# A change to a kernel

A Trainium2 kernel in Tile. Each change is traced through the code before it is run; then its result is given, and at the end why.

## The inputs

From the reference program:

~~~python
D_MODEL = 2048
BATCH = 1
SEQ = 512
DEPTH = 1
HEAD_DIM = 128
D_ATTN = D_MODEL // 2
N_ATTN_HEADS = D_ATTN // HEAD_DIM
D_GMLP = D_MODEL - D_ATTN
N_GMLP_HEADS = D_GMLP // HEAD_DIM
D_MIX = D_ATTN + D_GMLP
CHUNK = 128
Q_BLOCK = 128
D_FF = 4 * D_MODEL
D_IN_PROJ = 3 * D_ATTN + N_ATTN_HEADS + 2 * D_GMLP
EPS = 1e-6
kernel_name = "hymba_fox_gmlp_hybrid_block"
_first_inputs = setup_inputs
_narrow_inputs = setup_inputs
~~~

The reference program's inputs, by name, type and shape:

~~~text
x: float32 [1, 512, 2048]
norm_mix_g: float32 [1, 2048]
w_in: float32 [1, 2048, 5128]
b_f: float32 [1, 8]
gmlp_ln_g: float32 [1, 1024]
gmlp_ln_b: float32 [1, 1024]
w_s: float32 [1, 8, 128, 128]
b_s: float32 [1, 8, 128]
attn_out_g: float32 [1, 1024]
gmlp_out_g: float32 [1, 1024]
w_out: float32 [1, 2048, 2048]
norm_ffn_g: float32 [1, 2048]
w_ff1: float32 [1, 2048, 8192]
w_ff2: float32 [1, 8192, 2048]
norm_final_g: float32 [2048]
~~~

## The kernel

This version passes the check below. Parts that the changes do not touch are left out, as marked.

~~~python
# ... lines 1 to 4 stand in the diff
from concourse._compat import with_exitstack
F32 = mybir.dt.float32
F32R = mybir.dt.float32r
BF16 = mybir.dt.bfloat16
AF = mybir.ActivationFunctionType
ALU = mybir.AluOpType
AX = mybir.AxisListType
PE = mybir.EngineType.PE
P = 128
D = 2048
S = 512
NT = S // P
KT = D // P
DA = 1024
H = 8
DFF = 8192
NU = DFF // 512
EPS = 1e-6
GELU_C = math.sqrt(2.0 / math.pi)
GELU_B = 0.044715
MASKED = -1.0e30
G_MIX, G_OUT, G_FFN, B_S, B_F, G_LAST = 0, 16, 32, 48, 56, 57
AHEAD = 3
@with_exitstack
# ... lines 29 to 40 stand in the diff
    def s8(name, dtype=F32):
        return s8_pool.tile([P, 4, 512], dtype, tag="s8", name=name)
    def t2(name, dtype=F32):
        return t2_pool.tile([P, 512], dtype, tag="t2", name=name)
    def mm(name):
        return ps_mm.tile([P, 512], F32, tag="mm", name=name)
    def ax(name, which=0):
        return ps_ax.tile([P, 512], F32, tag=f"ax{which}", name=name)
    def f(ap):
        return ap.bitcast(F32)
    warm = t2("warm").bitcast(BF16)[:, 0:512]
    nc.vector.memset(warm, 0.0)
    nc.scalar.copy(sm.tile([P, 1], F32, tag="r", name="act_warm"), warm[:, 0:1])
    ident = const.tile([P, P], F32, name="ident")
    make_identity(nc, ident)
    ones_r = const.tile([P, P], F32R, name="ones_r")
    nc.gpsimd.memset(f(ones_r), 1.0)
    neg_half = const.tile([P, 1], F32, name="neg_half")
    nc.gpsimd.memset(neg_half, -0.5)
    one_col = const.tile([P, 1], F32, name="one_col")
    nc.gpsimd.memset(one_col, 1.0)
    mask = const.tile([P, P], F32, name="mask")
    nc.gpsimd.memset(mask, 0.0)
    nc.gpsimd.affine_select(out=mask, in_=mask, pattern=[[-1, P]], compare_op=ALU.is_ge,
                            fill=MASKED, base=0, channel_multiplier=1)
    cols = const.tile([P, 73], F32, name="cols")
    pwarm = ax("pwarm")
    for _ in range(12):
        nc.tensor.matmul(pwarm, lhsT=warm[:, 0:P], rhs=warm, start=True, stop=True)
    xh = [xs_pool.tile([P, 512], F32R, tag="xs", name=f"xh{k}") for k in range(KT)]
    xl = [xs_pool.tile([P, 512], F32R, tag="xs", name=f"xl{k}") for k in range(KT)]
    ss1 = const.tile([P, 512], F32, tag="ssum", name="ss1")
    xr = [s8(f"xr{c}") for c in range(4)]
    nc.scalar.dma_start(out=cols, in_=cols_in)
    def load_x(k, n, eng=None):
        (eng or nc.sync).dma_start(out=xr[k // 4][:, k % 4:k % 4 + n, :], in_=xT[k:k + n].rearrange("k p c -> p k c"))
    def split_x(k):
        t = xr[k // 4][:, k % 4, :]
        nc.scalar.copy(xh[k], t)
        nc.vector.tensor_tensor(xl[k], t, f(xh[k]), ALU.subtract)
    def square_x(k):
        t = xr[k // 4][:, k % 4, :]
        if k == 0:
            nc.scalar.activation(ss1, t, AF.Square)
        else:
            nc.scalar.activation(t, t, AF.Square)
            nc.gpsimd.tensor_tensor(ss1, ss1, t, ALU.add)
    def inv_root(dst, src, n, m, eps=EPS):
        nc.vector.tensor_scalar(dst, src, 1.0 / n, eps, ALU.mult, ALU.add)
        nc.gpsimd.tensor_tensor(dst, dst, neg_half[:, 0:1].broadcast_to([P, m]), ALU.pow)
    def sum_inv_root(r, ss, n, name):
        pr = ax(f"pr_{name}", 1)
        for tb in range(NT):
            nc.tensor.matmul(pr[:, tb:tb + 1], lhsT=ss[:, tb * P:(tb + 1) * P], rhs=one_col,
                             start=True, stop=True)
        inv_root(r, pr[:, 0:NT], n, NT)
    def spread_parts(r, name):
        dg, dh, dl = t2(f"dg_{name}"), t2(f"dh_{name}", F32R), t2(f"dl_{name}", F32R)
        for tb in range(NT):
            nc.vector.tensor_scalar(dg[:, tb * P:(tb + 1) * P], ident, r[:, tb:tb + 1], None, ALU.mult)
        nc.scalar.copy(dh, dg)
        nc.vector.tensor_tensor(dl, dg, f(dh), ALU.subtract)
        return dh, dl
    def spread(dst, dh, dl, name):
        pb = ax(f"pb_{name}", 1)
        nc.tensor.matmul(pb, lhsT=ones_r, rhs=dh, start=True, stop=False)
        nc.tensor.matmul(pb, lhsT=ones_r, rhs=dl, start=False, stop=True)
        nc.vector.tensor_copy(dst, pb)
    def mm3(ps, ah, al, bh, bl, start, stop):
        nc.tensor.matmul(ps, lhsT=ah, rhs=bh, start=start, stop=False)
        nc.tensor.matmul(ps, lhsT=ah, rhs=bl, start=False, stop=False)
        nc.tensor.matmul(ps, lhsT=al, rhs=bh, start=False, stop=stop)
    def split_w(raw, gcol, name, pool, tags):
        wh = pool.tile([P, 512], F32R, tag=tags[0], name=f"wh_{name}")
        wl = pool.tile([P, 512], F32R, tag=tags[1], name=f"wl_{name}")
        if gcol is None:
            nc.scalar.copy(wh, raw)
            nc.vector.tensor_tensor(wl, raw, f(wh), ALU.subtract)
        else:
            g = cols[:, gcol:gcol + 1]
            nc.scalar.activation(wh, raw, AF.Copy, scale=g)
            nc.vector.scalar_tensor_tensor(wl, raw, g, f(wh), ALU.mult, ALU.subtract)
        return wh, wl
    def load_pair(src, name, parts=1):
        raw = raw_pool.tile([P, 2, 512], F32, tag="raw", name=f"raw_{name}")
        flat = raw.rearrange("p a b -> p (a b)")
        for i in range(parts):
            c = slice(i * 1024 // parts, (i + 1) * 1024 // parts)
            nc.sync.dma_start(out=flat[:, c], in_=src[:, c])
        return raw
    units = []
    def unit(name, src, piece, nk, gcol, act, feature_major, done, pre=None, split=None, post=None):
        units.append(dict(name=name, src=src, piece=piece, nk=nk, gcol=gcol, act=act,
                          feature_major=feature_major, done=done, pre=pre, split=split,
                          post=post))
    tasks = []
    def start_task(gen, wait=1):
        tasks.append([wait, gen])
    def tick():
        for t in list(tasks):
            t[0] -= 1
            if t[0] <= 0:
                try:
                    t[0] = next(t[1])
                except StopIteration:
                    tasks.remove(t)
    def run_units():
        steps = [(u, k) for u in units for k in range(u["nk"])]
        ready, raws = {}, {}
        def prepare(i):
            u, k = steps[i]
            if u["pre"]:
                u["pre"](k)
            if k % 2 == 0:
                raws[0] = load_pair(u["src"][u["piece"] + k // 2], f"{u['name']}_{k}", 2 if u["pre"] and i == 0 else 1)
            if u["split"]:
                u["split"](k)
            ready[i] = split_w(raws[0][:, k % 2, :], None if u["gcol"] is None else u["gcol"] + k,
                               f"{u['name']}_{k}", w_pool, ("wh", "wl"))
            if u["post"]:
                u["post"](k)
        n = 0
        for i, (u, k) in enumerate(steps):
            while n < len(steps) and n <= i + AHEAD:
                prepare(n)
                n += 1
            if k == 0:
                u["ps"] = [mm(f"ps_{u['name']}_{m}") for m in range(4)]
            wh, wl = ready.pop(i)
            ah, al = u["act"](k)
            for m in range(4):
                c = slice(m * P, (m + 1) * P)
                first, last = k == 0, k == u["nk"] - 1
                if u["feature_major"]:
                    mm3(u["ps"][m], wh[:, c], wl[:, c], ah, al, first, last)
                else:
                    mm3(u["ps"][m], ah[:, c], al[:, c], wh, wl, first, last)
            if k == u["nk"] - 1:
                u["done"](u["ps"])
            tick()
        units.clear()
    def xact(k):
        return xh[k], xl[k]
    r1 = const.tile([P, NT], F32, name="r1")
    rB = const.tile([P, 512], F32, tag="rB", name="rB")
    def norm1_task():
        sum_inv_root(r1, ss1, D, "mix")
        parts = spread_parts(r1, "mix")
        yield 2
        spread(rB, *parts, "mix")
    v_half = {}
    def v_done(half):
        def done(ps):
            vh, vl = s8(f"vh{half}", F32R), s8(f"vl{half}", F32R)
            for tb in range(NT):
                r = r1[:, tb:tb + 1]
                nc.scalar.activation(vh[:, tb, :], ps[tb], AF.Copy, scale=r)
                nc.vector.scalar_tensor_tensor(vl[:, tb, :], ps[tb], r, f(vh[:, tb, :]), ALU.mult, ALU.subtract)
            v_half[half] = (vh, vl)
            if half == 0:
                gates()
        return done
    nFr = const.tile([P, 512], F32R, tag="nF", name="nFr")
    nFq = const.tile([P, NT, H], F32, name="nFq")
    gate = {}
    def gates_load():
        wf = t2("wf")[:, 0:P].rearrange("p (k c) -> p k c", c=H)
        nc.sync.dma_start(out=wf, in_=wf_in)
        gate["wf"], gate["wf2"] = wf, s8("wf2", F32R)
        nc.gpsimd.memset(gate["wf2"].bitcast(F32), 0.0)
        nc.gpsimd.memset(nFr.bitcast(F32), 0.0)
    def gates_prepare():
        wf_g = t2("wf_g")[:, 0:P].rearrange("p (k c) -> p k c", c=H)
        nc.vector.tensor_tensor(wf_g, gate["wf"], cols[:, 0:KT].unsqueeze(2).broadcast_to([P, KT, H]), ALU.mult)
        wf2_v = gate["wf2"].rearrange("p a b -> p (a b)").rearrange("p (k c) -> p k c", c=P)
        nc.scalar.copy(wf2_v[:, :, 0:H], wf_g)
        nc.vector.tensor_tensor(wf2_v[:, :, 32:32 + H], wf_g, f(wf2_v[:, :, 0:H]), ALU.subtract)
        gate["w"] = wf2_v
    def gates():
        pz = ax("pz")
        for k in range(KT):
            nc.tensor.matmul(pz, lhsT=gate["w"][:, k, :], rhs=xh[k], start=(k == 0), stop=False)
            nc.tensor.matmul(pz, lhsT=gate["w"][:, k, :], rhs=xl[k], start=False, stop=(k == KT - 1))
        start_task(gates_task(pz))
    def gates_task(pz):
        zf = t2("zf")
        nc.vector.tensor_copy(zf, pz)
        dup = t2("dup")[:, 0:P]
        nc.gpsimd.memset(dup, 0.0)
        for a in (0, 32):
            nc.vector.tensor_copy(dup[0:64, a:a + H], ident[0:64, 0:H])
            nc.vector.tensor_tensor(dup[0:64, a:a + H], dup[0:64, a:a + H], ident[0:64, 32:32 + H], ALU.add)
# ... lines 233 to 253 left out
        for tb in range(NT):
# ... lines 255 to 260 left out
    def qk_done(u):
        def done(ps):
            qkh, qkl = s8(f"qkh{u}", F32R), s8(f"qkl{u}", F32R)
            for m in range(4):
                t = t2(f"qkt{u}_{m}")
                nc.vector.scalar_tensor_tensor(t, ps[m], 1.0 / math.sqrt(128.0) if m < 2 else 1.0, rB,
                                               ALU.mult, ALU.mult)
                nc.scalar.copy(qkh[:, m, :], t)
                nc.vector.tensor_tensor(qkl[:, m, :], t, f(qkh[:, m, :]), ALU.subtract)
            qk[u] = (qkh, qkl)
            heads.append(2 * u)
            heads.append(2 * u + 1)
# ... lines 273 to 281 left out
    def head_task(h):
# ... lines 283 to 290 left out
        nFk, nFm = t2(f"nFk{h}"), t2(f"nFm{h}")
        nc.scalar.copy(nFk, pB)
        nc.vector.tensor_tensor(nFm.rearrange("p (t c) -> p t c", c=P), pB.rearrange("p (t c) -> p t c", c=P),
                                mask.unsqueeze(1).broadcast_to([P, NT, P]), ALU.add)
        p = {}
        def scores(qb):
            n = (qb + 1) * P
            q = slice(qb * P, n)
            pS = ax(f"pS{h}_{qb}")
            mm3(pS[:, 0:n], qkh[:, i, q], qkl[:, i, q], qkh[:, 2 + i, 0:n], qkl[:, 2 + i, 0:n], True, True)
            p[qb] = t2(f"p{h}_{qb}")
            mx = sm.tile([P, 2], F32, tag="mx", name=f"mx{h}_{qb}")
            m = mx[:, 0:1]
            if qb:
                nc.vector.tensor_tensor_reduce(p[qb][:, 0:qb * P], pS[:, 0:qb * P], nFk[:, 0:qb * P], 1.0, -3.0e38,
                                               ALU.add, ALU.max, accum_out=m)
            nc.vector.tensor_tensor_reduce(p[qb][:, q], pS[:, q], nFm[:, q], 1.0, m if qb else -3.0e38,
                                           ALU.add, ALU.max, accum_out=mx[:, 1:2])
            nFc = nFq[:, qb, h:h + 1]
            nc.vector.tensor_scalar(m, mx[:, 1:2], nFc, None, ALU.subtract)
            nc.vector.tensor_scalar(m, m, -1.0, nFc, ALU.mult, ALU.subtract)
            rs = sm.tile([P, 1], F32, tag="rs", name=f"rs{h}_{qb}")
            nc.scalar.activation(p[qb][:, 0:n], p[qb][:, 0:n], AF.Exp, bias=m, accum_out=rs)
            nc.vector.reciprocal(rs, rs)
            nc.vector.tensor_scalar(p[qb][:, 0:n], p[qb][:, 0:n], rs, None, ALU.mult)
        def transposes(qb):
            q = slice(qb * P, (qb + 1) * P)
            pT = ax(f"pT{h}_{qb}", 1)
            for kb in range(qb + 1):
                nc.tensor.transpose(pT[:, kb * P:(kb + 1) * P], p[qb][:, kb * P:(kb + 1) * P], ident)
            pTv = pT.rearrange("p (k c) -> p k c", c=P)[:, 0:qb + 1, :]
            nc.scalar.copy(pth[:, 0:qb + 1, q], pTv)
            nc.vector.tensor_tensor(ptl[:, 0:qb + 1, q], pTv, f(pth[:, 0:qb + 1, q]), ALU.subtract)
        scores(0)
        yield 1
        scores(1)
        yield 1
        scores(2)
        yield 1
        pth, ptl = s8(f"pth{h}", F32R), s8(f"ptl{h}", F32R)
        transposes(0)
        scores(3)
        yield 1
        transposes(1)
        yield 1
        transposes(2)
        yield 1
        transposes(3)
        yield 3
        vh, vl = v_half[h // 4]
        pO = ax(f"pO{h}", 1)
        for kb in range(NT):
            c = slice(kb * P, S)
            mm3(pO[:, c], vh[:, kb, hc], vl[:, kb, hc], pth[:, kb, c], ptl[:, kb, c], kb == 0, kb == NT - 1)
        if h % 4 == 0:
            attnT[h // 4] = s8(f"attnT{h // 4}")
        a = attnT[h // 4][:, h % 4, :]
        nc.scalar.copy(a, pO)
        if h == 0:
            attnT["ss"] = const.tile([P, 512], F32, tag="ssum", name="ssa")
            nc.gpsimd.tensor_tensor(attnT["ss"], a, a, ALU.mult)
        else:
            sq = t2(f"sqa{h}")
            nc.gpsimd.tensor_tensor(sq, a, a, ALU.mult)
            nc.gpsimd.tensor_tensor(attnT["ss"], attnT["ss"], sq, ALU.add)
        if h == H - 1:
            yield 3
            r = sm.tile([P, NT], F32, tag="rt", name="rt_attn")
            sum_inv_root(r, attnT["ss"], DA, "attn")
            parts = spread_parts(r, "attn")
            yield 5
            spread(rA, *parts, "attn")
    def attn_split_task():
        for c in range(2):
            attn_h[c], attn_l[c] = s8(f"ah{c}", F32R), s8(f"al{c}", F32R)
            for j in range(4):
                nc.scalar.copy(attn_h[c][:, j, :], attnT[c][:, j, :])
                nc.vector.tensor_tensor(attn_l[c][:, j, :], attnT[c][:, j, :], f(attn_h[c][:, j, :]), ALU.subtract)
                yield 1
    def gelu_take(ps, dst):
        for tb in range(NT):
            nc.scalar.activation(dst[:, tb, :], ps[tb], AF.Copy, scale=r1[:, tb:tb + 1])
    def gelu_twice(z, name):
        w = t2(f"w{name}")
        nc.scalar.activation(w, z, AF.Square)
        nc.vector.scalar_tensor_tensor(w, w, 1.0 / GELU_B, z, ALU.add, ALU.mult)
        nc.scalar.activation(w, w, AF.Tanh, scale=GELU_C * GELU_B)
        nc.vector.scalar_tensor_tensor(z, w, 1.0, z, ALU.add, ALU.mult)
    gv, gvh, gvl = {}, {}, {}
    bn = const.tile([P, NT, 2, 6], F32, name="bn")
    mv = const.tile([P, NT, 2], F32, name="mv")
    rstd = const.tile([P, NT], F32, name="rstd")
    gate_w = {}
    def spatial_weight(h):
        ws = sm.tile([P, P], F32, tag="sel", name=f"ws{h}", bufs=2)
        wsh = sm.tile([P, P], F32R, tag="wsh", name=f"wsh{h}", bufs=2)
        wsl = sm.tile([P, P], F32R, tag="wsl", name=f"wsl{h}", bufs=2)
# ... lines 388 to 390 left out
        nc.scalar.copy(wsh, ws)
        nc.vector.tensor_tensor(wsl, ws, f(wsh), ALU.subtract)
        gate_w[h] = wsh, wsl
    def zv_done(c):
        def done(ps):
            gv[c] = s8(f"gv{c}")
            gelu_take(ps, gv[c])
            start_task(zv_task(c))
        return done
    def zv_task(c):
        if c == 0:
            gate_w["ln"] = s8("ln")
            nc.scalar.dma_start(out=gate_w["ln"], in_=ln_in.broadcast_to([P, 4, 512]))
        for tb in range(NT):
            gelu_twice(gv[c][:, tb, :], f"zv{c}_{tb}")
            nc.vector.bn_stats(bn[:, tb, c, :], gv[c][:, tb, :])
            yield 1
# ... lines 408 to 410 left out
        for tb in range(NT):
            nc.vector.bn_aggr(mv[:, tb, :], bn[:, tb, :, :].rearrange("p a b -> p (a b)"))
        inv_root(rstd.unsqueeze(2), mv[:, :, 1:2], 1.0, NT, 4.0 * EPS)
        yield 1
        for cc in range(2):
            gvh[cc], gvl[cc] = s8(f"gvh{cc}", F32R), s8(f"gvl{cc}", F32R)
            for tb in range(NT):
                g = gv[cc][:, tb, :]
                nc.vector.scalar_tensor_tensor(g, g, mv[:, tb, 0:1], ln[:, cc, :], ALU.subtract, ALU.mult)
                nc.vector.scalar_tensor_tensor(g, g, rstd[:, tb:tb + 1], ln[:, 2 + cc, :], ALU.mult, ALU.add)
                nc.scalar.copy(gvh[cc][:, tb, :], g)
                nc.vector.tensor_tensor(gvl[cc][:, tb, :], g, f(gvh[cc][:, tb, :]), ALU.subtract)
                yield 1
    ssg = const.tile([P, NT, 2], F32, name="ssg")
    rg = const.tile([P, NT], F32, name="rg")
    rG = const.tile([P, 512], F32, tag="rB", name="rG")
    gm_h, gm_l = [None] * 2, [None] * 2
    def zu_done(c):
        def done(ps):
            u = s8(f"u{c}")
            gelu_take(ps, u)
            start_task(mix_task(c, u))
        return done
    def mix_task(c, u):
        def mix(j):
            h = 4 * c + j
            hc = slice(j * P, (j + 1) * P)
            pm = ax(f"pm{h}").rearrange("p (t c) -> p t c", c=P)
            wsh, wsl = gate_w[h]
            mm3(pm, wsh, wsl, gvh[c][:, :, hc], gvl[c][:, :, hc], True, True)
            nc.vector.scalar_tensor_tensor(u[:, :, hc], pm, cols[:, B_S + h:B_S + h + 1], u[:, :, hc],
                                           ALU.add, ALU.mult)
        def turn(j):
            if j == 0:
                gm_h[c], gm_l[c] = s8(f"gh{c}", F32R), s8(f"gl{c}", F32R)
            pg = ax(f"pg{c}_{j}", 1 - j % 2)
            for tb in range(NT):
                nc.tensor.transpose(pg[:, tb * P:(tb + 1) * P], u[:, tb, j * P:(j + 1) * P], ident)
            nc.scalar.copy(gm_h[c][:, j, :], pg)
            nc.vector.tensor_tensor(gm_l[c][:, j, :], pg, f(gm_h[c][:, j, :]), ALU.subtract)
        for tb in range(NT):
            gelu_twice(u[:, tb, :], f"zu{c}_{tb}")
            spatial_weight(4 * c + tb) if tb < 2 else None
            yield 1
        yield 2
        mix(0)
        spatial_weight(4 * c + 2)
        yield 1
        mix(1)
        spatial_weight(4 * c + 3)
        yield 2
        mix(2)
        yield 1
        mix(3)
        turn(0)
        if c == 0:
            start_task(attn_split_task())
        yield 2
        turn(1)
        yield 1
        turn(2)
        for tb in range(NT):
            nc.scalar.activation(t2(f"sqg{c}_{tb}"), u[:, tb, :], AF.Square, accum_out=ssg[:, tb, c:c + 1])
        if c == 1:
            nc.vector.tensor_reduce(rg, ssg, axis=AX.X, op=ALU.add)
            inv_root(rg, rg, DA, NT, 4.0 * EPS)
            parts = spread_parts(rg, "gm")
        yield 1
        turn(3)
        if c == 1:
            yield 4
# ... lines 482 to 488 stand in the diff
            if c != 2:
                oa[c] = s8(f"oa{c}")
            for m in range(4):
                k = 4 * c + m
                o = part[k] = t2(f"part{k}") if c == 2 else oa[c][:, m, :]
                nc.vector.tensor_tensor(o, ps[m], rA, ALU.mult)
                nc.gpsimd.tensor_tensor(o, o, f(xh[k]), ALU.add)
                nc.gpsimd.tensor_tensor(o, o, f(xl[k]), ALU.add)
        return done
    def g_done(c):
        def done(ps):
            if c == 2:
                oa[c] = s8(f"oa{c}")
# ... lines 502 to 613 stand in the diff
            load_x(1, 1, nc.scalar)
        elif k % 2 == 0:
            load_x(k, 2)
    def first_post(k):
        square_x(k)
        if k == 4:
            gates_load()
        if k == 12:
            gates_prepare()
        if k == KT - 1:
            start_task(norm1_task(), AHEAD)
    def in_unit(i, name, feature_major, done, *hooks):
        unit(name, win, 8 * i, KT, G_MIX, xact, feature_major, done, *hooks)
    in_unit(0, "v0", False, v_done(0), first_load, split_x, first_post)
    in_unit(1, "qk0", True, qk_done(0))
    in_unit(2, "qk1", True, qk_done(1))
    in_unit(3, "v1", False, v_done(1))
    in_unit(4, "qk2", True, qk_done(2))
    in_unit(5, "qk3", True, qk_done(3))
    in_unit(6, "zv0", False, zv_done(0))
    in_unit(7, "zv1", False, zv_done(1))
    in_unit(8, "zu0", False, zu_done(0))
    in_unit(9, "zu1", False, zu_done(1))
    def a_unit(c):
        unit(f"oa{c}", wout, 8 * c, 8, G_OUT,
             lambda k: (attn_h[k // 4][:, k % 4, :], attn_l[k // 4][:, k % 4, :]), True, a_done(c))
    def g_unit(c):
        unit(f"og{c}", wout, 8 * c + 4, 8, G_OUT + 8,
             lambda k: (gm_h[k // 4][:, k % 4, :], gm_l[k // 4][:, k % 4, :]), True, g_done(c))
    a_unit(0)
    a_unit(1)
    g_unit(0)
    g_unit(1)
    a_unit(2)
    a_unit(3)
# ... lines 649 to 669 stand in the diff
def kernel(**inputs):
    import numpy as _np
    import concourse.bacc as _bacc
    import concourse.tile as _tile
    from concourse import mybir as _mybir
    from concourse.bass_utils import run_bass_kernel_spmd as _run
    a = {k: _np.asarray(v) for k, v in inputs.items()}
    w_in = a["w_in"][0]
    z0 = 3 * DA + H
    order = [w_in[:, 2 * DA:2 * DA + 512]]
    for u in range(4):
        if u == 2:
            order.append(w_in[:, 2 * DA + 512:3 * DA])
        order += [w_in[:, 256 * u:256 * (u + 1)], w_in[:, DA + 256 * u:DA + 256 * (u + 1)]]
    order += [w_in[:, z0 + DA:z0 + 2 * DA], w_in[:, z0:z0 + DA]]
    columns = [a["norm_mix_g"][0], a["attn_out_g"][0], a["gmlp_out_g"][0], a["norm_ffn_g"][0], a["b_s"][0].reshape(-1)]
    forget = _np.zeros((1, P), a["b_f"].dtype)
    forget[0, 0:H] = forget[0, 32:32 + H] = a["b_f"][0]
    laid = {
        "xT": a["x"][0].T.reshape(KT, P, S),
        "win": _pieces(_np, _np.concatenate(order, axis=1)),
        "wf": w_in[:, 3 * DA:z0].reshape(KT, P, H).transpose(1, 0, 2),
        "wout": _pieces(_np, a["w_out"][0]),
        "w1": _pieces(_np, a["w_ff1"][0]),
        "w2": a["w_ff2"][0].reshape(NU, 2, 2, P, 4, 512).transpose(0, 4, 1, 3, 2, 5).reshape(-1, P, 1024),
        "cols": _np.concatenate([_np.concatenate(columns).reshape(56, P), forget, a["norm_final_g"].reshape(KT, P)]).T,
# ... lines 696 to 704 left out
    args.append(nc.dram_tensor("out_0_dram", (D, S), F32, kind="ExternalOutput").ap())
# ... lines 706 to 708 left out
    return _np.ascontiguousarray(r.results[0]["out_0_dram"].T).reshape(1, S, D)
~~~

## The check

Each version is built for the chip and then run in the instruction-level simulator with its race detector on. The run must end, and the outputs must be finite and agree with the reference within bounds. A version can fail by a data race, a semaphore race, a deadlock, NaN or inf, wrong values, a read of memory that it has not written, or a refusal by the build. The simulator fills memory that was never written with NaN and refuses most reads of bytes that still belong to an earlier tile. Tile gives a tile its slot at its first write; tiles of one tag take their slots in the order in which the code first writes them, while other ready work may be reordered; a deadlock over slots is found when the kernel is built.

## Change 1, to the kernel above

~~~diff
--- before.py
+++ after.py
@@ -1,4 +1,5 @@
 import math
+from contextlib import ExitStack
 import concourse.bass as bass
 from concourse import mybir
 from concourse.masks import make_identity
@@ -29,12 +30,16 @@
 def hybrid_block(ctx, tc, xT, win, wf_in, wout, w1, w2, cols_in, ln_in, ws_in, out):
     nc = tc.nc
     const = ctx.enter_context(tc.tile_pool(name="const", bufs=1))
-    xs_pool = ctx.enter_context(tc.tile_pool(name="xs_pool", bufs=32))
+    sm = ctx.enter_context(tc.tile_pool(name="sm", bufs=4))
     raw_pool = ctx.enter_context(tc.tile_pool(name="raw_pool", bufs=4))
-    w_pool = ctx.enter_context(tc.tile_pool(name="w_pool", bufs=4))
-    s8_pool = ctx.enter_context(tc.tile_pool(name="s8_pool", bufs=10))
-    t2_pool = ctx.enter_context(tc.tile_pool(name="t2_pool", bufs=8))
-    sm = ctx.enter_context(tc.tile_pool(name="sm", bufs=4))
+    dram = ctx.enter_context(tc.tile_pool(name="dram", bufs=1, space=bass.MemoryType.DRAM))
+    early = ExitStack()
+    def early_pool(name, bufs):
+        return early.enter_context(tc.tile_pool(name=name, bufs=bufs, reuse_waits="tile"))
+    w_pool = early_pool("w_pool", 4)
+    xs_pool = early_pool("xs_pool", 32)
+    s8_pool = early_pool("s8_pool", 10)
+    t2_pool = early_pool("t2_pool", 8)
     ps_mm = ctx.enter_context(tc.tile_pool(name="ps_mm", bufs=6, space=bass.MemoryType.PSUM))
     ps_ax = ctx.enter_context(tc.tile_pool(name="ps_ax", bufs=1, space=bass.MemoryType.PSUM))
     ctx.enter_context(tc.manual_schedule(engines={PE}))
@@ -482,7 +487,6 @@
             spread(rG, *parts, "gm")
     oa = {}
     ffn = {}
-    rF = const.tile([P, 512], F32, tag="rB", name="rF")
     part = {}
     def a_done(c):
         def done(ps):
@@ -502,112 +506,283 @@
             for m in range(4):
                 k = 4 * c + m
                 o, t = oa[c][:, m, :], t2(f"x2_{k}")
+                g = cols[:, G_FFN + k:G_FFN + k + 1]
                 nc.vector.tensor_tensor(t, ps[m], rG, ALU.mult)
                 nc.vector.tensor_tensor(o, part[k], t, ALU.add)
-                nc.scalar.copy(xh[k], o)
-                nc.vector.tensor_tensor(xl[k], o, f(xh[k]), ALU.subtract)
+                nc.scalar.activation(xh[k], o, AF.Copy, scale=g)
+                nc.vector.scalar_tensor_tensor(xl[k], o, g, f(xh[k]), ALU.mult, ALU.subtract)
                 if k == 0:
                     ffn["ss"] = const.tile([P, 512], F32, tag="ssum", name="ssf")
                     nc.scalar.activation(ffn["ss"], o, AF.Square)
                 else:
                     nc.scalar.activation(t, o, AF.Square)
                     nc.gpsimd.tensor_tensor(ffn["ss"], ffn["ss"], t, ALU.add)
+            start_task(turn_x2(c), 6)
             if c == 3:
                 start_task(norm2_task(), 6)
         return done
+    r2 = const.tile([P, NT], F32, name="r2")
+    x2d = [dram.tile([P, NT, 512], F32, name=f"x2d{c}") for c in range(4)]
+    def turn_x2(c):
+        xt = s8(f"x2t{c}")
+        for m in range(4):
+            pt = ax(f"px{c}_{m}", m % 2)
+            for tb in range(NT):
+                nc.tensor.transpose(pt[:, tb * P:(tb + 1) * P], oa[c][:, m, tb * P:(tb + 1) * P], ident)
+            nc.scalar.copy(xt[:, :, m * P:(m + 1) * P], pt.rearrange("p (t c) -> p t c", c=P))
+            yield 2
+        nc.sync.dma_start(out=x2d[c], in_=xt)
     def norm2_task():
         r = sm.tile([P, NT], F32, tag="rt", name="rt_ffn")
         sum_inv_root(r, ffn["ss"], D, "ffn")
-        parts = spread_parts(r, "ffn")
-        yield 4
-        spread(rF, *parts, "ffn")
-    sq2 = {}
+        nc.vector.tensor_tensor(r2, r, r, ALU.mult)
+        yield 1
+    NF = 7
+    A11, A12, A22, S1, S2, S3, S4 = range(NF)
+    fac = [dram.tile([NF, P, 1024], F32, name=f"fac{u}") for u in range(NU)]
     def f1_done(u):
         def done(ps):
-            sh, sl = s8(f"sh{u}", F32R), s8(f"sl{u}", F32R)
+            sq = s8(f"sq{u}")
             for m in range(4):
-                a = t2(f"a{u}_{m}")
-                nc.vector.scalar_tensor_tensor(a, ps[m], 0.0, rF, ALU.max, ALU.mult)
-                nc.scalar.activation(a, a, AF.Square)
-                nc.scalar.copy(sh[:, m, :], a)
-                nc.vector.tensor_tensor(sl[:, m, :], a, f(sh[:, m, :]), ALU.subtract)
-            sq2[u] = (sh, sl)
+                nc.scalar.activation(sq[:, m, :], ps[m], AF.Relu)
+                nc.scalar.activation(sq[:, m, :], sq[:, m, :], AF.Square)
+            start_task(factors_task(u, sq))
         return done
-    def f2_done(fb):
-        def done(ps):
-            for m in range(4):
-                a = oa[fb][:, m, :]
-                nc.vector.tensor_tensor(a, a, ps[m], ALU.add)
-        return done
-    def s_act(u):
-        return lambda k: (sq2[u][0][:, k, :], sq2[u][1][:, k, :])
-    def last_unit():
-        sh, sl = sq2[NU - 1]
-        n = S // 2
-        sums = const.tile([P, 512], F32, tag="ssum", name="ssl")
-        for half in range(2):
-            c = slice(half * n, (half + 1) * n)
-            ss, sq = sums[:, c], None
-            for fb in range(4):
-                for m in range(4):
-                    a, mc = oa[fb][:, m, c], slice(m * P, (m + 1) * P)
-                    ps = mm(f"psl_{half}_{fb}_{m}")[:, 0:n]
-                    for k in range(4):
-                        wh, wl = last_w[fb, k]
-                        mm3(ps, wh[:, mc], wl[:, mc], sh[:, k, c], sl[:, k, c], k == 0, k == 3)
-                    nc.vector.tensor_tensor(a, a, ps, ALU.add)
-                    if sq is not None:
-                        nc.vector.tensor_tensor(ss, ss, sq, ALU.add)
-                    if fb == 0 and m == 0:
-                        nc.scalar.activation(ss, a, AF.Square)
-                    else:
-                        sq = t2(f"sql{half}_{fb}_{m}")[:, 0:n]
-                        nc.scalar.activation(sq, a, AF.Square)
-                    g = cols[:, G_LAST + 4 * fb + m:G_LAST + 4 * fb + m + 1]
-                    nc.scalar.activation(a, a, AF.Copy, scale=g)
-                    tick()
-            start_task(last_norm(half, (ss, sq), c, n), 3)
+    def factors_task(u, sq):
+        def v(t):
+            return t.rearrange("p (j c) -> p j c", j=2)
+        a11, a21 = sq[:, 0:2, 0:256], sq[:, 0:2, 256:512]
+        a12, a22 = sq[:, 2:4, 0:256], sq[:, 2:4, 256:512]
+        s = s8(f"s{u}")
+        s1, s2, s3, s4 = (v(s[:, i, :]) for i in range(4))
+        form = [a11, a12, a22, s1, s2, s3, s4]
+        def put(i, n):
+            t = s8(f"fc{u}_{i}", F32R)
+            for k in range(n):
+                h, l = v(t[:, 2 * k, :]), v(t[:, 2 * k + 1, :])
+                nc.scalar.copy(h, form[i + k])
+                nc.vector.tensor_tensor(l, form[i + k], f(h), ALU.subtract)
+            nc.sync.dma_start(out=fac[u][i:i + n].rearrange("i p c -> p i c"),
+                              in_=f(t)[:, 0:2 * n, :].rearrange("p (i a) c -> p i (a c)", i=n))
+        nc.gpsimd.tensor_tensor(s1, a21, a22, ALU.add)
+        nc.gpsimd.tensor_tensor(s3, a11, a21, ALU.subtract)
+        yield 2
+        put(A11, 2)
+        yield 2
+        nc.gpsimd.tensor_tensor(s2, s1, a11, ALU.subtract)
+        nc.gpsimd.tensor_tensor(s4, a12, s2, ALU.subtract)
+        put(A22, 2)
+        yield 3
+        put(S2, 2)
+        yield 2
+        put(S4, 1)
+    def second_product():
+        def pool(name, bufs):
+            return ctx.enter_context(tc.tile_pool(name=name, bufs=bufs, reuse_waits="tile"))
+        acc_pool = pool("acc_pool", 1)
+        s_pool = pool("s_pool", 4)
+        y_pool = pool("y_pool", 6)
+        f_pool = pool("f_pool", NF)
+        raw2 = pool("raw2", 4)
+        tmp_pool = pool("tmp_pool", 1)
+        w2_pool = pool("w2_pool", 3)
+        acc = {(th, q): acc_pool.tile([P, 2, 512], F32, name=f"acc{th}{q}") for th in range(2) for q in range(4)}
+        NK = NU // 2
+        LAST = NK - 1
+        P1, P2, P3, P4, P5, P6, P7 = range(1, 8)
+        left = {P1: A11, P2: A12, P3: S4, P4: A22, P5: S1, P6: S2, P7: S3}
+        usual = (P1, P2, P6, P5, P7, P3, P4)
+        final = (P1, P2, P5, P6, P3, P7, P4)
+        units2 = [(kc, n) for kc in range(NK) for n in range(2)]
+        def order_of(x):
+            return final if units2[x] == (LAST, 1) else usual
+        groups = [(x, p, h) for x in range(len(units2)) for p in order_of(x) for h in range(2)]
+        raws, facs, ready = {}, {}, {}
+        def load(x, b, h):
+            if x >= len(units2):
+                return
+            kc, n = units2[x]
+            t = (raw_pool if h == 0 else raw2).tile([P, 2, 512], F32, tag="raw", name=f"raw{x}_{b}_{h}")
+            row, col = divmod(b, 2)
+            nc.sync.dma_start(out=t.rearrange("p a b -> p (a b)"), in_=w2[((2 * kc + h) * 4 + 2 * n + col) * 2 + row])
+            raws[x, b, h] = t.rearrange("p a b -> p (a b)")
+        B11, B12, B21, B22 = range(4)
+        def load_factor(kc, p):
+            if kc >= NK:
+                return
+            t = f_pool.tile([P, 2, 1024], F32R, tag="fac", name=f"fac{kc}_{p}")
+            for h in range(2):
+                nc.sync.dma_start(out=f(t)[:, h, :], in_=fac[2 * kc + h][left[p]])
+            facs[kc, p] = t
+        def prepare(i):
+            x, p, h = groups[i]
+            def raw(b):
+                return raws[x, b, h]
+            if (p == P6 and order_of(x) is usual) or (p == P5 and order_of(x) is final):
+                t2t = tmp_pool.tile([P, 1024], F32, tag=f"tmp{h}", name=f"tmp{x}_{h}")
+                nc.vector.tensor_tensor(raw(B11), raw(B12), raw(B11), ALU.subtract)
+                nc.vector.tensor_tensor(t2t, raw(B22), raw(B11), ALU.subtract)
+                raws[x, "t2", h] = t2t
+                nc.gpsimd.tensor_tensor(raw(B12), raw(B22), raw(B12), ALU.subtract)
+            src = {P1: B11, P2: B21, P3: B22, P4: B21, P5: B11, P6: "t2", P7: B12}[p]
+            if p == P4:
+                pass
+            s = raws[x, src, h]
+            wh = w2_pool.tile([P, 1024], F32R, tag="wh", name=f"wh{x}_{p}_{h}")
+            wl = w2_pool.tile([P, 1024], F32R, tag="wl", name=f"wl{x}_{p}_{h}")
+            nc.scalar.copy(wh, s)
+            nc.vector.tensor_tensor(wl, s, f(wh), ALU.subtract)
+            if p == P6:
+                nc.vector.tensor_tensor(raw(B21), raw(B21), raws[x, "t2", h], ALU.subtract)
+            ready[i] = wh, wl
+            freed = {P5: B11, P7: B12, P3: B22, P4: B21}.get(p)
+            if freed is not None:
+                nxt = {P5: B11, P7: B21, P3: B12, P4: B22}[p]
+                load(x + 1, nxt, h)
+        def take(bank, how):
+            for t in range(2):
+                how(t, bank[t])
+        def add_ps(c):
+            def how(t, ps):
+                nc.vector.tensor_tensor(acc[c][:, t, :], acc[c][:, t, :], ps, ALU.add)
+            return how
+        def keep(name):
+            s = s_pool.tile([P, 2, 512], F32, tag="s", name=name)
+            def how(t, ps):
+                nc.scalar.copy(s[:, t, :], ps)
+            return s, how
+        def add_kept(c, s, first, bank):
+            if first:
+                for t in range(2):
+                    nc.vector.tensor_tensor(acc[c][:, t, :], s[:, t, :], bank[t], ALU.add)
+            else:
+                take(bank, add_ps(c))
+                nc.gpsimd.tensor_tensor(acc[c], acc[c], s, ALU.add)
+        sums = const.tile([P, NT, 4], F32, name="sums")
+        rl = const.tile([P, NT], F32, name="rl")
+        def load_x2(th, q):
+            t = y_pool.tile([P, 2, 512], F32, tag="y", name=f"x2l{th}{q}")
+            nc.sync.dma_start(out=t, in_=x2d[q][:, 2 * th:2 * th + 2, :])
+            return t
+        def settle(th, q, x2l):
+            a = acc[th, q]
+            for t in range(2):
+                tb = 2 * th + t
+                nc.vector.scalar_tensor_tensor(a[:, t, :], a[:, t, :], r2[:, tb:tb + 1], x2l[:, t, :],
+                                               ALU.mult, ALU.add)
+                nc.scalar.activation(x2l[:, t, :], a[:, t, :], AF.Square, accum_out=sums[:, tb, q:q + 1])
+        def finish(th):
+            tbs = slice(2 * th, 2 * th + 2)
+            r = rl[:, tbs]
+            nc.vector.tensor_reduce(r, sums[:, tbs, :], axis=AX.X, op=ALU.add)
+            inv_root(r, r, D, 2)
+            for q in range(4):
+                for t in range(2):
+                    e = nc.vector if t == 0 else nc.gpsimd
+                    e.tensor_scalar(acc[th, q][:, t, :], acc[th, q][:, t, :], rl[:, 2 * th + t:2 * th + t + 1], None, ALU.mult)
+            yield 3
+            for q in range(4):
+                y = y_pool.tile([P, 4, 256], F32, tag="y", name=f"y{th}{q}")
+                for jj in range(2):
+                    ps = mm(f"pt{th}{q}{jj}")
+                    for j in range(2):
+                        for t in range(2):
+                            c = 2 * jj + j
+                            nc.tensor.transpose(ps[:, j * 256 + t * P:j * 256 + (t + 1) * P],
+                                                acc[th, q][:, t, c * P:(c + 1) * P], ident)
+                    for j in range(2):
+                        k = 4 * q + 2 * jj + j
+                        g = cols[:, G_LAST + k:G_LAST + k + 1]
+                        d = y[:, 2 * jj + j, :]
+                        if j:
+                            nc.vector.tensor_scalar(d, ps[:, 256:512], g, None, ALU.mult)
+                        else:
+                            nc.scalar.activation(d, ps[:, 0:256], AF.Copy, scale=g)
+                nc.sync.dma_start(out=out[q * 512:(q + 1) * 512, th * 256:(th + 1) * 256].rearrange("(m p) c -> p m c", p=P),
+                                  in_=y)
+                if q == 1:
+                    yield 1
+        banks, kept = {}, {}
+        def evacuate(x, p):
+            kc, n = units2[x]
+            first, end = kc == 0, kc == LAST
+            o = order_of(x)
+            name = f"{x}_{p}"
+            lo, hi = 2 * n, 2 * n + 1
+            X, Y, Z = banks["X"], banks.get("Y"), banks.get("Z")
+            def done(c):
+                if end:
+                    settle(*c, x2_for[c])
+            if p == P1:
+                kept[1], how = keep(f"k1_{x}")
+                take(X, how)
+                if end:
+                    for c in ((0, lo), (0, hi), (1, hi), (1, lo)):
+                        x2_for[c] = load_x2(*c)
+            elif p == P2:
+                add_kept((0, lo), kept[1], first, Y)
+                done((0, lo))
+            elif p == P6:
+                kept[2], how = keep(f"k2_{x}")
+                take(X, how)
+            elif p == P5:
+                kept[5], how = keep(f"k5_{x}")
+                take(Z, how)
+            elif p == P7:
+                add_kept((1, hi), kept[5], first, X)
+                if o is final:
+                    take(X, add_ps((1, lo)))
+                done((1, hi))
+            elif p == P3:
+                add_kept((0, hi), kept[2], first, Z)
+                done((0, hi))
+                if o is final:
+                    start_task(finish(0), 1)
+            elif p == P4:
+                b = banks["W"] if o is final else X
+                if first:
+                    take(b, lambda t, ps: nc.scalar.copy(acc[1, lo][:, t, :], ps))
+                else:
+                    take(b, add_ps((1, lo)))
+                done((1, lo))
+                if o is final:
+                    start_task(finish(1), 1)
+        x2_for = {}
+        for p in usual:
+            load_factor(0, p)
+            if p in (P1, P2, P6, P5):
+                for h in range(2):
+                    load(0, {P1: B11, P2: B21, P6: B12, P5: B22}[p], h)
+        n_ready = 0
+        for i, (x, p, h) in enumerate(groups):
+            while n_ready < len(groups) and n_ready <= i + 2:
+                prepare(n_ready)
+                n_ready += 1
+            kc, n = units2[x]
+            chain = {P1: "X", P6: "X", P7: "X", P4: "X", P2: "Y", P5: "Z", P3: "Z"}[p]
+            new = p in (P1, P2, P5)
+            if p == P4 and order_of(x) is final:
+                chain, new = "W", True
+            if h == 0 and new:
+                banks[chain] = [mm(f"b{chain}{x}_{t}") for t in range(2)]
+            wh, wl = ready.pop(i)
+            a = facs[kc, p]
+            for j in range(2):
+                for t in range(2):
+                    c = slice(j * 256 + t * P, j * 256 + (t + 1) * P)
+                    ah, al = a[:, h, c], a[:, h, 512 + j * 256 + t * P:512 + j * 256 + (t + 1) * P]
+                    bh, bl = wh[:, j * 512:(j + 1) * 512], wl[:, j * 512:(j + 1) * 512]
+                    start, stop = new and h == 0 and j == 0, h == 1 and j == 1
+                    for w, (l, r) in enumerate(((ah, bh), (ah, bl), (al, bh))):
+                        nc.tensor.matmul(banks[chain][t], lhsT=l, rhs=r, start=start and w == 0,
+                                         stop=stop and w == 2, skip_group_check=True)
+            if h == 1:
+                evacuate(x, p)
+                if n == 1:
+                    load_factor(kc + 1, p)
+            tick()
         while tasks:
             tick()
-    def last_norm(half, squares, c, n):
-        nt = n // P
-        pr = ax(f"pr_last{half}", 0)
-        for j in range(nt):
-            for i, ss in enumerate(squares):
-                nc.tensor.matmul(pr[:, j:j + 1], lhsT=ss[:, j * P:(j + 1) * P], rhs=one_col,
-                                 start=(i == 0), stop=(i == 1))
-        r = sm.tile([P, NT], F32, tag="rt", name=f"rt_last{half}")[:, 0:nt]
-        inv_root(r, pr[:, 0:nt], D, nt)
-        dg = t2(f"dg_last{half}")[:, 0:n]
-        for j in range(nt):
-            nc.vector.tensor_scalar(dg[:, j * P:(j + 1) * P], ident, r[:, j:j + 1], None, ALU.mult)
-        yield 3
-        pb = ax(f"pb_last{half}", 1)[:, 0:n]
-        nc.tensor.matmul(pb, lhsT=f(ones_r), rhs=dg, start=True, stop=True)
-        rT = t2(f"rT{half}")[:, 0:n]
-        nc.scalar.copy(rT, pb)
-        for fb in range(4):
-            split = 3 if half else 2
-            for e, ms in ((nc.vector, slice(0, split)), (nc.gpsimd, slice(split, 4))):
-                a = oa[fb][:, ms, c]
-                row = pb if half and e is nc.vector else rT
-                e.tensor_tensor(a, a, row.unsqueeze(1).broadcast_to([P, ms.stop - ms.start, n]), ALU.mult)
-            parts = 2 if half and fb == 3 else 1
-            for i in range(parts):
-                w = 4 // parts
-                rows = slice(fb * 512 + i * w * P, fb * 512 + (i + 1) * w * P)
-                nc.sync.dma_start(out=out[rows, c].rearrange("(m p) c -> p m c", p=P),
-                                  in_=oa[fb][:, i * w:(i + 1) * w, c])
-            yield 2
-    last_w = {}
-    def last_weights_task():
-        for kp in range(2):
-            for fb in range(4):
-                raw = load_pair(w2[((NU - 1) * 4 + fb) * 2 + kp], f"last{fb}_{kp}")
-                for kk in range(2):
-                    last_w[fb, 2 * kp + kk] = split_w(raw[:, kk, :], None, f"last{fb}_{2 * kp + kk}",
-                                                      xs_pool, ("xs", "xs"))
-                yield 1
     def first_load(k):
         if k == 0:
             load_x(0, 1)
@@ -649,21 +824,15 @@
     g_unit(2)
     g_unit(3)
     def f1_unit(u):
-        unit(f"f{u}", w1, 8 * u, KT, G_FFN, xact, True, f1_done(u))
-    def f2_unit(u):
-        for fb in range(4):
-            unit(f"g{u}_{fb}", w2, (4 * u + fb) * 2, 4, None, s_act(u), True, f2_done(fb))
-    f1_unit(0)
-    for u in range(1, NU):
+        unit(f"f{u}", w1, 8 * u, KT, None, xact, True, f1_done(u))
+    for u in range(NU):
         f1_unit(u)
-        if u < NU - 1:
-            f2_unit(u - 1)
     start_task(attention_task())
     run_units()
-    start_task(last_weights_task())
-    f2_unit(NU - 2)
-    run_units()
-    last_unit()
+    while tasks:
+        tick()
+    early.close()
+    second_product()
 def _pieces(np, w):
     k, c = w.shape
     return w.reshape(k // 256, 2, P, c // 512, 512).transpose(3, 0, 2, 1, 4).reshape(-1, P, 1024)
~~~

### Trace

1. Diff in order.
 - Pools: `sm` moves; `dram` pool added; `w_pool`, `xs_pool`, `s8_pool` (still 10), `t2_pool` go in an `early` stack.
 - `rF` is removed.
 - `g_done`: `xh`/`xl` now carry `g`; `start_task(turn_x2(c), 6)` is added.
 - `turn_x2`: new s8 tile `x2t{c}`, PSUM tags `ax0`/`ax1`, DRAM `x2d`.
 - `norm2_task` writes `r2`.
 - `f1_done`/`factors_task`: s8 tiles `sq`, `s`, `fc`, DRAM `fac`.
 - `f2_done`, `last_unit`, `last_norm`, `last_weights_task` are removed; `second_product` is added with seven pools, banks from `mm`, and Winograd products P1 to P7.
 - Unit list: only f1 units remain, then a drain of `tasks`, `early.close()`, `second_product()`.

2. Pools and space. Early pools hold w 4*2*2 KiB = 16, xs 64, s8 80, t2 16, giving 176 KiB. The later ones hold acc 32, s 16, y 24, f 7*8 = 56, raw2 16, tmp 8, w2 24, also 176 KiB. `const` gains only `r2`, `sums` and `rl`, under 200 bytes. The late phase needs no more than the early one, whose size the passing kernel already had. `reuse_waits="tile"` is an argument whose behaviour the printed lines do not define.

3. `g_done` numerics. `nc.scalar.activation(xh[k], o, AF.Copy, scale=g)` and the matching subtract fold the norm gain into x2, and `f1_unit` now passes gcol `None`, so the gain is applied once. The token scale r leaves relu squared as r*r, which `nc.vector.tensor_tensor(r2, r, r, ALU.mult)` stores per token. `settle` multiplies by it with tokens on partitions. Consistent.

4. `turn_x2` slots: does `xt = s8(f"x2t{c}")` find one of 10 slots? Live s8 tiles when g units run:
 - `attn_h[0..1]`, `attn_l[0..1]`: 4 tiles. `a_unit(2)` and `a_unit(3)` still read them through `attn_h[k // 4]`, and both stand after `g_unit(1)`.
 - `gm_h[0..1]`, `gm_l[0..1]`: 4 tiles, read until `g_unit(3)`.
 - `oa[0]`, `oa[1]`: 2 tiles from `if c != 2: oa[c] = s8(...)`.
 
 That is 4 + 4 + 2 = 10, all of the pool. The choice to hold c == 2 in t2 tiles (`part[k] = t2(...) if c == 2`) fits that count: `oa[2]` comes only in `g_done(2)`, after the attention factors are dead. `x2t0` would be the eleventh.

5. When does `x2t0` want its slot? `g_done(0)` runs at g0's k=7 and queues wait 6. The `tick()` of the same step leaves 5. Ticks at g1's k=0, 1, 2, 3 leave 4, 3, 2, 1, and the one at k=4 starts the generator. So m=0 is written into the PE order after g1's k=4 matmuls; `yield 2` puts m=1 after g1's k=6, m=2 after a2's k=0, and m=3 after a2's k=2.

6. Can the wait for the slot be harmless? The first write of `x2t0` is `nc.scalar.copy(xt[:, :, 0:P], ...)` from `pt` of m=0 in `ax0`. With no slot free, that copy stays pending, so `ax0` stays occupied. m=1 fills `ax1`; its copy writes the same `xt` and pends too. m=2 asks for `ax(f"px0_2", 0)`: `ps_ax` has `bufs=1` per tag, so its transposes need the m=0 copy to finish first.

7. Does PE go round m=2? `ctx.enter_context(tc.manual_schedule(engines={PE}))` keeps PE in the written order, so the m=2 transposes sit ahead of a2's k=1 matmul and all of a3. Slot sources:
 - `attn_h`/`attn_l` c=0 are read until a3's k=3, c=1 until a3's k=7; both lie behind m=2.
 - `gm_*` end with g3, also behind m=2.
 - `oa[0]` ends with m=3 of this very task; `oa[1]` with `turn_x2(1)`, later still.
 
 None of the ten can be released before m=2 issues. The cycle is: m=2 transposes wait for `ax0`, which waits for the m=0 copy, which waits for an s8 slot, which waits for a3 matmuls (or m=3), which wait for m=2 on PE. Reordering on ScalarE cannot open it, because the copy lacks storage rather than a turn.

8. Recheck of the count: might one of the ten be dead? `g_unit` uses `k // 4` with nk=8, so both c of `gm_h` and `gm_l` are read in g2 and g3. `a_unit` likewise has nk=8 with both c. `oa[0]` is read as `oa[c][:, m, ...]` for m=2 and m=3. All ten stand. `t2` tiles come from another pool.

9. Remaining places, briefly. `factors_task`: S1 = A21+A22, S2 = S1-A11, S3 = A11-A21, S4 = A12-S2, with `put` pairs matching the enumeration A11..S4. `prepare` makes T1 in B11, T2 in `t2t`, T3 in B12, and B21-T2 in B21, the negative of T4, so P4 is added. Chain X holds P1, +P6, +P7, +P4; Z holds P5, +P3. `evacuate` gives C11, C22, C12, C21 correctly, and the final order uses bank W for P4 after adding U3. The w2 index `((2*kc+h)*4+2*n+col)*2+row` matches the host layout (u, fb, kp).

10. PSUM in the second product: X, Y and Z take 6 of 6 `mm` slots; W comes after Y's reader, so a slot can be free. The restart of an accumulation after a mid-group read uses start False and the bits stay set; the Trainium skill's PSUM page allows a synchronised read of a partial sum inside a group. Reads of `x2d` and `fac` follow their writers through Tile's tracking of DRAM tiles. No earlier fault was found.

11. Weighing: the algebra and layouts hold, while steps 4 to 8 give a slot cycle on every schedule that keeps PE in written order. It is met when the build schedules `turn_x2(0)`, before any simulation. The forecast is a deadlock over slots of tag `s8`. The remaining doubt is whether the PE schedule is as strict as `manual_schedule` says.

Verdict before the run: it deadlocks (chance of passing: 7 in 100).

### Result

The version deadlocked.

~~~text
DeadlockException: Deadlock detected!
Tile x2t0_5003 (needed by I-5009, InstTensorCopy from kernel.py::532) is waiting for a slot of tag 's8' of pool 's8_pool' (bufs=10); all of that tag's slots are held by ah0_4179, ah1_4286, al0_4180, al1_4287, gh0_4154, gh1_4578, gl0_4155, gl1_4579, oa0_4517, oa1_4730.
Tile px0_2_5116 (needed by I-5117, InstMatmult from kernel.py::531) is waiting for a slot of tag 'ax0' of pool 'ps_ax' (bufs=1); all of that tag's slots are held by px0_0_5004.
Tile wh_oa2_5_5140 (needed by I-5142, InstActivation from kernel.py::126) is waiting for a slot of tag 'wh' of pool 'w_pool' (bufs=4); all of that tag's slots are held by wh_oa2_1_5028, wh_oa2_2_5052, wh_oa2_3_5096, wh_oa2_4_5124.
Tile raw_oa3_4_5304 (needed by I-5305, InstDMACopy from kernel.py::134) is waiting for a slot of tag 'raw' of pool 'raw_pool' (bufs=4); all of that tag's slots are held by raw_oa2_4_5122, raw_oa2_6_5162, raw_oa3_0_5204, raw_oa3_2_5244.
If the tiles on a line above must be live at the same time, raise bufs= for their tag or give some of them another tag.
  line 875, in kernel: with _tile.TileContext(nc) as tc:
~~~

## Trying a fix

Steps 4 to 8 found this fault: x2t0 is the eleventh tile of tag s8, px0_2 waits behind px0_0 in ax0, and the ten named holders need later PE work. The wh and raw waits follow. Turning through short-lived t2 tiles needs no s8 slot and no added space.

~~~diff
--- before.py
+++ after.py
@@ -525,12 +525,12 @@
     x2d = [dram.tile([P, NT, 512], F32, name=f"x2d{c}") for c in range(4)]
     def turn_x2(c):
-        xt = s8(f"x2t{c}")
         for m in range(4):
             pt = ax(f"px{c}_{m}", m % 2)
             for tb in range(NT):
                 nc.tensor.transpose(pt[:, tb * P:(tb + 1) * P], oa[c][:, m, tb * P:(tb + 1) * P], ident)
-            nc.scalar.copy(xt[:, :, m * P:(m + 1) * P], pt.rearrange("p (t c) -> p t c", c=P))
+            xt = t2(f"x2t{c}_{m}").rearrange("p (t c) -> p t c", c=P)
+            nc.scalar.copy(xt, pt.rearrange("p (t c) -> p t c", c=P))
+            nc.sync.dma_start(out=x2d[c][:, :, m * P:(m + 1) * P], in_=xt)
             yield 2
-        nc.sync.dma_start(out=x2d[c], in_=xt)
     def norm2_task():
         r = sm.tile([P, NT], F32, tag="rt", name="rt_ffn")
~~~

Each x2t piece now needs one of eight t2 slots and frees it after its own store. The four part tiles held from a_done(2) to g_done(2) leave four, and no store waits on later PE work, so the cycle is gone. Space is unchanged. The four strided stores cover x2d[c] exactly. The remaining risk is the second product and its reused space, which the build had not reached. Chance of passing: 77 in 100.

The patched version passed the check.

The pass confirms that the `s8` request in `turn_x2` was the fault and that the second product builds and runs correctly under the check; the patched version was not run on a chip. The patch cures the fault for the check. It keeps every transpose and the whole change, and gives up only the single store per `x2d[c]`, which becomes four stores of 128 columns per token block. No other printed place needs mending.

## Why change 1 failed

The rule comes from the description of the check, the code and the message: a tile gets its slot at its first write, and the build deadlocks when work on an in-order engine that waits on that write stands ahead of all the work that could free a slot.

Before the change nothing asked for an `s8` slot beyond those ten until `oa[3]` in `a_done(3)`, which stands after a3's last matmuls, the last readers of `attn_h` and `attn_l`.

On a chip. The build stops while the instructions are being ordered, so no program exists and nothing reaches a chip.

The trace in hindsight. The forecast was right, by the real cause. Step 4's count of ten holders decided it, and steps 5 to 7 closed the cycle: m=0 after g1's k=4, m=2 after a2's k=0, before a2's k=1. Recounted, these hold and agree with `wh_oa2_1` being among the held tiles. The two 176 KiB totals also hold.

Step 2 on `reuse_waits="tile"` and step 10 on DRAM tracking rest on builder behaviour not printed. The patched version keeps the pools, the factor and product code and the `mm` banks, so its pass settles those doubts for the check. The trace named no second fault, and the run showed none.

To carry over. When a task in a kernel with a hand-ordered PE takes a new tile of a full tag, list every live holder at its first write and check that at least one holder's last reader does not stand behind PE work that waits on that write, here through a one-buffer PSUM tag.
